# A change to a kernel

A Trainium2 kernel in Tile. Each change is traced through the code before it is run; then its result is given, and at the end why.

## The inputs

From the reference program:

~~~python
D_MODEL = 1024
BATCH = 1
SEQ = 1024
DEPTH = 2
GRID_W = 64
CTX_LEN = 256
N_MIXERS = 2
EPS = 1e-6
S5_GC = 16
S5_G = D_MODEL // S5_GC
S5_P = 64
MLA_H = 16
MLA_NOPE = 64
MLA_ROPE = 32
MLA_V = 64
MLA_QL = D_MODEL // 2
MLA_KVL = D_MODEL // 4
MLA_QK = MLA_NOPE + MLA_ROPE
ROPE_BASE = 10000.0
Q_BLOCK = 128
FFN_HIDDEN = ((8 * D_MODEL + 3 * 256 - 1) // (3 * 256)) * 256
kernel_name = 'hybrid_s5_mla_adaln_prefix_trunk'
_drawn_inputs = setup_inputs
def setup_inputs(seed: int = 0) -> dict:
    key = jax.random.key(seed)
    ks = iter(jax.random.split(key, 64))
    f32 = jnp.float32
    D = D_MODEL
    NA = (DEPTH + 1) // 2
    NB = DEPTH // 2
    def nrm(shape, scale):
        return jax.random.normal(next(ks), shape, f32) * scale
    n = jnp.arange(S5_P, dtype=f32)
    return {
        'x': nrm((BATCH, SEQ, D), 1.0),
        'c': nrm((BATCH, D), 1.0),
        'ctx': nrm((BATCH, CTX_LEN, D), 1.0),
        'c_ctx': nrm((D,), 1.0),
        'mod_w': nrm((DEPTH, D, 6 * D), 0.5 * D ** -0.5),
        'mod_b': nrm((DEPTH, 6 * D), 0.02),
        'norm_mix': 1.0 + nrm((DEPTH, D), 0.02),
        'norm_ffn': 1.0 + nrm((DEPTH, D), 0.02),
        'ffn_w_in': nrm((DEPTH, D, 2 * FFN_HIDDEN), D ** -0.5),
        'ffn_w_out': nrm((DEPTH, FFN_HIDDEN, D), FFN_HIDDEN ** -0.5),
        's5_w_in': nrm((NA, D, D), D ** -0.5),
        's5_A_re': -0.5 + nrm((NA, 2, S5_G, S5_P), 0.01),
        's5_A_im': math.pi * n + nrm((NA, 2, S5_G, S5_P), 0.01),
        's5_log_step': jax.random.uniform(next(ks), (NA, 2, S5_G), f32, math.log(1e-3), math.log(1e-1)),
        's5_B_re': nrm((NA, 2, S5_G, S5_P, S5_GC), (2 * S5_GC) ** -0.5),
        's5_B_im': nrm((NA, 2, S5_G, S5_P, S5_GC), (2 * S5_GC) ** -0.5),
        's5_C_re': nrm((NA, 2, S5_G, S5_GC, S5_P), S5_P ** -0.5),
        's5_C_im': nrm((NA, 2, S5_G, S5_GC, S5_P), S5_P ** -0.5),
        's5_D': nrm((NA, D), 1.0),
        's5_w_glu': nrm((NA, D, 2 * D), D ** -0.5),
        's5_w_out': nrm((NA, D, D), D ** -0.5),
        'mla_w_in': nrm((NB, D, MLA_QL + MLA_KVL + MLA_ROPE), D ** -0.5),
        'mla_q_a_norm': 1.0 + nrm((NB, MLA_QL), 0.02),
        'mla_kv_a_norm': 1.0 + nrm((NB, MLA_KVL), 0.02),
        'mla_w_q_b': nrm((NB, MLA_QL, MLA_H * MLA_QK), MLA_QL ** -0.5),
        'mla_w_kv_b': nrm((NB, MLA_KVL, MLA_H * (MLA_NOPE + MLA_V)), MLA_KVL ** -0.5),
        'mla_q_norm': 1.0 + nrm((NB, MLA_QK), 0.02),
        'mla_k_norm': 1.0 + nrm((NB, MLA_QK), 0.02),
        'mla_w_o': nrm((NB, MLA_H * MLA_V, D), (MLA_H * MLA_V) ** -0.5),
    }
def setup_inputs(seed=0):
    import zlib
    import numpy as np
    out = dict(_drawn_inputs(seed))
    spreads = {}
    factors = {'ctx': 7.948,
     'c_ctx': 3.31,
     'norm_mix': 8.0,
     'norm_ffn': 6.52,
     's5_A_re': 8.0,
     's5_A_im': 3.028,
     's5_log_step': 3.649,
     's5_B_re': 4.44,
     's5_B_im': 4.391,
     's5_C_re': 4.298,
     's5_C_im': 4.118,
     'mla_q_a_norm': 8.0,
     'mla_kv_a_norm': 8.0,
     'mla_w_q_b': 2.831,
     'mla_q_norm': 8.0,
     'mla_k_norm': 8.0}
    for name, (base, spread) in spreads.items():
        noise = np.random.default_rng([zlib.crc32(name.encode()), seed]).standard_normal(out[name].shape)
        drawn = base * np.exp(spread * noise) if base else spread * noise
        out[name] = __import__('jax').numpy.asarray(drawn.astype(out[name].dtype))
    for name, factor in factors.items():
        out[name] = (out[name] * factor).astype(out[name].dtype)
    return out
~~~

## The kernel

This version passes the check below. Parts that the changes do not touch are left out, as marked.

~~~python
import math
import numpy as np
import concourse.bass as bass
import concourse.tile as tile
from concourse import mybir
F32 = mybir.dt.float32
F32R = mybir.dt.float32r
I32 = mybir.dt.int32
AF = mybir.ActivationFunctionType
ALU = mybir.AluOpType
AX = mybir.AxisListType
PSUM = bass.MemoryType.PSUM
DRAM = bass.MemoryType.DRAM
D = 1024
SEQ = 1024
CTX = 256
TB = 8
JC = CTX // TB
JL = SEQ // TB
J = JC + JL
TOK = CTX + SEQ
HID = 2816
NH = HID // 128
G = 64
P = 64
C16 = 16
HEADS = 16
QK = 96
EPS = 1e-6
GRID_W = 64
ROPE = 32
ROPE_BASE = 10000.0
MAGIC = 12582912.0
TWO_PI_DOWN = 6.283185
# ... lines 35 to 38 left out
SCALE = QK ** -0.5
def _units(w):
    k, n = w.shape
    return np.ascontiguousarray(
        w.reshape(k // 128, 128, n // 128, 128).transpose(2, 1, 0, 3)).reshape(n // 128, 128, k)
def _swap_index():
    i = np.arange(ROPE).reshape(2, 2, ROPE // 4)
    return i[:, ::-1].reshape(-1)
def _rope_rows():
    half = ROPE // 2
    n = np.arange(SEQ)
    row = (n // GRID_W).astype(np.float32)
    col = (n % GRID_W).astype(np.float32)
    inv = np.float32(ROPE_BASE) ** (-np.arange(0, half, 2, dtype=np.float32) / np.float32(half))
    ang = np.stack([row[:, None] * inv, col[:, None] * inv], axis=1).astype(np.float32)
    cos, sin = np.cos(ang), np.sin(ang)
    c = np.stack([cos, cos], axis=2).reshape(SEQ, ROPE).T
    s = np.stack([-sin, sin], axis=2).reshape(SEQ, ROPE).T
    order = (8 * np.arange(JL)[None, :] + np.arange(TB)[:, None]).reshape(-1)
    return c[:, order].astype(np.float32), s[:, order].astype(np.float32)
def _constants():
    k = {}
    k["ident"] = np.eye(128, dtype=np.float32)
    idx = np.zeros((128, J), np.float32)
    j = np.arange(J)
    idx[:64] = j
    idx[64:] = np.where(j < JC, JC - 1 - j, J - 1 + JC - j)
    k["idx"] = idx
    dm = np.zeros((128, C16), np.float32)
    for p in range(128):
        if p % 32 < 16:
            dm[p, p % 32] = 1.0
    k["dmask"] = dm
    c, s = _rope_rows()
    one = np.ones((64, SEQ), np.float32)
    k["tq"] = np.stack([np.concatenate([one, c, s]), np.concatenate([c, s, one])], axis=1).reshape(128, 2 * SEQ)
    tk = np.concatenate([c, s, c, s])
    tc_ = np.concatenate([np.ones((ROPE, CTX)), np.zeros((ROPE, CTX))] * 2).astype(np.float32)
    k["tk"] = np.concatenate([tc_, tk], axis=1).astype(np.float32)
    r = np.arange(128)
    m = np.ones((128, 2 * 128), np.float32)
    m[:, 0:128] = ((r[:, None] < 64) & (r[:, None] % 32 == r[None, :] % 32))
    k["sel"] = m
    qs = np.zeros((128, 8), np.float32)
    qs[:96, 0] = 1.0
    qs[:32, 1] = 1.0
    qs[64:, 1] = 1.0
    qs[:64, 2] = 1.0
    qs[64:, 3] = 1.0
    qs[:32, 4] = 1.0
    k["rsel"] = qs
    return k
def _prepare(inp):
# ... lines 92 to 99 left out
    o["cT"] = cc.reshape(2, 8, 128).transpose(2, 1, 0).reshape(128, 16)
    mw = a["mod_w"]
    o["mw0"] = mw[0][:, :2048].reshape(8, 128, 4, 512).transpose(2, 1, 0, 3).reshape(4, 128, 4096)
    o["mt0"] = mw[0][:, 2048:].T.reshape(32, 128, D)
    o["mt1"] = mw[1].T.reshape(48, 128, D)
    o["modb"] = a["mod_b"].reshape(2, 48, 128).transpose(2, 0, 1).reshape(128, 96)
# ... lines 106 to 113 left out
    o["are"] = a["s5_A_re"][0].transpose(0, 2, 1).reshape(128, G)
    o["aim"] = a["s5_A_im"][0].transpose(0, 2, 1).reshape(128, G)
    o["ls"] = np.repeat(a["s5_log_step"][0][:, None, :], P, axis=1).reshape(128, G)
    o["bre"] = a["s5_B_re"][0].transpose(0, 2, 1, 3).reshape(128, G * C16)
    o["bim"] = a["s5_B_im"][0].transpose(0, 2, 1, 3).reshape(128, G * C16)
    o["cre"] = a["s5_C_re"][0].transpose(0, 3, 1, 2).reshape(128, G * C16)
    o["cim"] = a["s5_C_im"][0].transpose(0, 3, 1, 2).reshape(128, G * C16)
    dk = np.zeros((4, 32, 16), np.float32)
    dk[:, :16, :] = a["s5_D"][0].reshape(16, 4, 16).transpose(1, 2, 0)
    o["dk"] = dk.reshape(128, 16)
    w = a["mla_w_in"][0]
    sw = _swap_index()
# ... lines 126 to 149 left out
def trunk(tc, I, out, dbg=None):
    nc = tc.nc
    dbg = dbg or {}
    V, S, Q, T = nc.vector, nc.scalar, nc.gpsimd, nc.tensor
    dma = nc.sync.dma_start
    def mul(o, a, b, e=V):
        e.tensor_tensor(o, a, b, op=ALU.mult)
    def add(o, a, b, e=V):
        e.tensor_tensor(o, a, b, op=ALU.add)
    def sub(o, a, b, e=V):
        e.tensor_tensor(o, a, b, op=ALU.subtract)
    def ts(o, a, s1, s2, o0, o1, e=V):
        e.tensor_scalar(o, a, s1, s2, op0=o0, op1=o1)
    def copy(o, a):
        S.activation(o, a, AF.Copy)
    def split(h, l, x):
        S.activation(h, x, AF.Copy)
        V.tensor_tensor(l, x, h.bitcast(F32), op=ALU.subtract)
    opened = []
    def pool(name, bufs=1, side="left", space=None):
        kw = {} if space is None else {"space": space}
        cm = tc.tile_pool(name=name, bufs=bufs, side=side, reuse_waits="tile", **kw)
        p = cm.__enter__()
        opened.append((p, cm))
        return p
    def close(*ps):
        for p in ps:
            i = [k for k, (q, _) in enumerate(opened) if q is p][0]
            opened.pop(i)[1].__exit__(None, None, None)
    cp = pool("root")
    wp = pool("w", 3)
    dcm = tc.tile_pool(name="dr", bufs=1, space=DRAM)
    dp = dcm.__enter__()
    pp = None
    def psA():
        return pp.tile([128, 2, 512], F32, name="psA", tag="psA", bufs=2)
    def psB(n=4):
        return pp.tile([128, 512], F32, name="psB", tag="psB", bufs=n)
    def load_w(ap, n):
        raw = wp.tile([128, 1024], F32, name="wr", tag="wr")
        h = wp.tile([128, 1024], F32R, name="wh", tag="wh")
        l = wp.tile([128, 1024], F32R, name="wl", tag="wl")
        dma(raw[:, :n * 128], ap)
        split(h[:, :n * 128], l[:, :n * 128], raw[:, :n * 128])
        return h, l
    def mm3(outs, w, xs, nk):
        h, l = w
        for k in range(nk):
            wk = slice(k * 128, k * 128 + 128)
            for i, (ww, part) in enumerate(((l, 0), (h, 1), (h, 0))):
                for n, o in enumerate(outs):
                    T.matmul(o, ww[:, wk], xs(k, n)[part],
                             start=(k == 0 and i == 0), stop=(k == nk - 1 and i == 2))
    def const(name, w, p=cp):
        t = p.tile([128, w], F32, name=name)
        dma(t, I[name])
        return t
    ident = const("ident", 128)
    sel = const("sel", 256)
    ones = sel[:, 128:256]
    modb = const("modb", 96)
# ... lines 211 to 213 left out
    eps = cp.tile([128, 1], F32, name="eps")
    V.memset(eps, EPS)
    hpi = cp.tile([128, 1], F32, name="hpi")
    V.memset(hpi, math.pi / 2)
    magic = cp.tile([128, 1], F32, name="magic")
    V.memset(magic, MAGIC)
    modv = [cp.tile([128, 48, 2], F32, name=f"mod{l}") for l in range(2)]
    amul = cp.tile([128, 4, 8, 2], F32, name="amul")
    def mod_bias(l, i0, i1):
        add(modv[l][:, i0:i1, :], modv[l][:, i0:i1, :],
            modb[:, l * 48 + i0:l * 48 + i1, None].to_broadcast([128, i1 - i0, 2]))
    def mod_gain(l, half):
        i = (1 if half == 0 else 4) * 8
        n = 2 * l + half
        V.scalar_tensor_tensor(amul[:, n], modv[l][:, i:i + 8, :], 1.0,
                               gn[:, n * 8:n * 8 + 8, None].to_broadcast([128, 8, 2]),
                               op0=ALU.add, op1=ALU.mult)
    def mshift(l, half, ft, v):
        return modv[l][:, (0 if half == 0 else 24) + ft, v:v + 1]
    def mgate(l, half, ft, v):
        return modv[l][:, (16 if half == 0 else 40) + ft, v:v + 1]
    def rstd_of(p, sq_fns, dim, ncol, nsub, pst):
        acc = p.tile([128, ncol], F32, name="acc", tag="nacc", bufs=1)
        for i, f in enumerate(sq_fns):
            if i == 0:
                f(acc)
            else:
                sq = p.tile([128, ncol], F32, name="sq", tag="ns", bufs=3)
                f(sq)
                add(acc, acc, sq)
        pt = pst()
        w = ncol // nsub
        for n in range(nsub):
            T.matmul(pt[:, n, :w], ones, acc[:, n * w:n * w + w], start=True, stop=True)
        r = p.tile([128, ncol], F32, name="rst", tag="nr", bufs=1)
        S.activation(acc.rearrange("p (n w) -> p n w", n=nsub), pt[:, :nsub, :w], AF.Sqrt,
                     bias=eps, scale=1.0 / dim)
        V.reciprocal(r, acc)
        return r
    def modnorm(p, xs, ncol, nsub, ranges, l, half, outs, pst, shape=lambda t: t):
        def sqf(x):
            return lambda o: S.activation(shape(o), x, AF.Square)
        r = rstd_of(p, [sqf(x) for x in xs], D, ncol, nsub, pst)
        for ft in range(8):
            t = p.tile([128, ncol], F32, name="nt", tag="ns", bufs=3)
            mul(shape(t), xs[ft], shape(r))
            for view, v in ranges:
                ts(view(t), view(t), amul[:, 2 * l + half, ft, v:v + 1], mshift(l, half, ft, v),
                   ALU.mult, ALU.add)
            o = outs(ft)
            split(o[:, 0, :ncol], o[:, 1, :ncol], t)
    def mixed(t):
        return t.rearrange("p (t j) -> p t j", j=J)
    R0 = ((lambda t: mixed(t)[:, :, 0:JC], 1), (lambda t: mixed(t)[:, :, JC:J], 0))
    RL = ((lambda t: t, 0),)
    RC = ((lambda t: t, 1),)
    def hl_of(tiles, w):
        return lambda k, n: (tiles[k][:, 0, n * w:n * w + w], tiles[k][:, 1, n * w:n * w + w])
    ubd = [dp.tile([128, TOK], F32, name=f"ub{f}") for f in range(8)]
    ybd = [dp.tile([128, TOK], F32, name=f"yb{f}") for f in range(8)]
    ktd = [dp.tile([8, 32, 240], F32, name=f"kd{f}") for f in range(8)]
    xld = dp.tile([128, 8, SEQ], F32, name="xld")
    qd = dp.tile([HEADS, 2, 128, 2, 512], F32, name="qd")
    kd = dp.tile([HEADS, 128, 2, TOK], F32, name="kdr")
    vd = dp.tile([HEADS, 128, 10, 128], F32, name="vd")
    rkd = dp.tile([10, HEADS, 128], F32, name="rkd")
    rsd = dp.tile([HEADS, SEQ], F32, name="rsd")
    od = dp.tile([HEADS, 2, 128, 512], F32, name="od")
    pp = pool("ps0", 4, space=PSUM)
    sp = pool("s5p")
    r8 = sp.tile([128, G], F32, name="r8")
    f8 = sp.tile([128, G], F32, name="f8")
    bp = [sp.tile([128, TB, G], F32, name=n) for n in ("bpr", "bpi")]
    cpw = [sp.tile([128, TB, G], F32, name=n) for n in ("cpr", "cpi")]
    bbr = sp.tile([128, G + 1, C16], F32, name="bbr")
    bbi = sp.tile([128, G + 1, C16], F32, name="bbi")
    ccr = sp.tile([128, G, C16], F32, name="ccr")
    cni = sp.tile([128, G, C16], F32, name="cni")
    def frac(o, y, n):
        ts(n, y, MAGIC, MAGIC, ALU.add, ALU.subtract)
        sub(o, y, n)
    def trig(c, s, f, a, sign=1.0):
        S.activation(a, f, AF.Abs)
        S.activation(s, f, AF.Sin, scale=sign * TWO_PI_DOWN)
        S.activation(c, a, AF.Sin, scale=-TWO_PI_DOWN, bias=hpi)
    def mod_first(st):
        cT = st.tile([128, 8, 2], F32, name="cT")
        dma(cT.rearrange("p a b -> p (a b)"), I["cT"])
        S.activation(cT, cT, AF.Silu)
        m2 = st.tile([2, 2048], F32, name="m2")
        for n in range(4):
            pt = psB()
            for k in range(8):
                if k % 4 == 0:
                    mw = st.tile([128, 4, 512], F32, name="mw", bufs=3)
                    dma(mw.rearrange("p a b -> p (a b)"), I["mw0"][n][:, k * 512:k * 512 + 2048])
                T.matmul(pt[0:2, :], cT[:, k, :], mw[:, k % 4, :], start=k == 0, stop=k == 7)
            copy(m2[:, n * 512:n * 512 + 512], pt[0:2, :])
        pt = psB()
        for i in range(16):
            T.transpose(pt[:, 2 * i:2 * i + 2], m2[0:2, i * 128:i * 128 + 128], ident[0:2, 0:2])
        add(modv[0][:, 0:16, :], pt[:, :32].rearrange("p (a b) -> p a b", b=2),
            modb[:, 0:16, None].to_broadcast([128, 16, 2]))
        mod_gain(0, 0)
    def discretise(st):
        W = G
        def small(name, dt=F32):
            return st.tile([128, W], dt, name=name)
        are, aim, ls = small("are"), small("aim"), small("ls")
# ... lines 323 to 327 left out
        def tanh_exp(o, x):
            S.activation(t1, x, AF.Tanh, scale=0.5)
            ts(t2, t1, -1.0, 1.0, ALU.mult, ALU.add)
            V.reciprocal(t2, t2)
            ts(t1, t1, 1.0, 1.0, ALU.mult, ALU.add)
            mul(o, t1, t2)
# ... lines 334 to 353 left out
        pr = st.tile([128, 9, W], F32, name="pr")
        pi = st.tile([128, 9, W], F32, name="pi")
# ... lines 356 to 366 left out
        m1 = st.tile([128, 8, W], F32, name="m1")
        m3_ = st.tile([128, 8, W], F32, name="m3")
# ... lines 369 to 379 left out
        qr = st.tile([128, 8, W], F32, name="qr")
        qi = st.tile([128, 8, W], F32, name="qi")
# ... lines 382 to 389 left out
        for o, x in zip(bp, (qr, qi)):
            V.tensor_copy(o[0:64], x[0:64, ::-1, :])
            S.activation(o[64:128], x[64:128], AF.Copy)
        for o, x in zip(cpw, (pr, pi)):
            S.activation(o[0:64], x[0:64, 1:9], AF.Copy)
            V.tensor_copy(o[64:128], x[64:128, 8:0:-1, :])
        den, cr, ci, li = small("den"), small("cr"), small("ci"), aim
        mul(den, la, la)
        mul(t1, li, li)
# ... lines 399 to 411 left out
        gh = G // 2
        for g0 in (0, gh):
            bre = st.tile([128, gh, C16], F32, name="bre")
            bim = st.tile([128, gh, C16], F32, name="bim")
            tb = st.tile([128, gh, C16], F32, name="tb")
# ... lines 417 to 429 left out
        S.activation(cni, cni, AF.Copy, scale=-1.0)
    hp = pool("s5h", 8, "right")
    st = pool("st")
    def w_in_chunk(c, xc):
        h = []
        def outs(ft):
            o = hp.tile([128, 2, 640], F32R, name="h")
            h.append(o)
            return o
        modnorm(st, [xc[:, f] for f in range(8)], 640, 2, R0, 0, 0, outs, psA)
        return h
    def w_in_mm(c, h):
        for m in range(8):
            w = load_w(I["swi"][m], 8)
            pt = psA()
            mm3([pt[:, 0, :320], pt[:, 1, :320]], w, hl_of(h, 320), 8)
            ut = hp.tile([128, 640], F32, name="ut", bufs=2)
            copy(ut.rearrange("p (n w) -> p n w", n=2), pt[:, :, :320])
            dma(ubd[m][:, c * 640:c * 640 + 640], ut)
    def load_x(c):
        x = st.tile([128, 8, 640], F32, name="xc", bufs=1)
        for f in range(0, 8, 2):
            dma(x[:, f:f + 2], I["xT"][:, f:f + 2, c * 640:c * 640 + 640])
        return x
    x = load_x(0)
    mod_first(st)
    h = w_in_chunk(0, x)
    discretise(st)
    w_in_mm(0, h)
    h = w_in_chunk(1, load_x(1))
    w_in_mm(1, h)
    close(st, hp)
    idx = const("idx", J, sp)
    dmask = const("dmask", C16, sp)
    dk = const("dk", 16, sp)
    gp = pool("gr", 2)
    def stacks(g0):
        sh = [128, 4, TB, C16]
        def pw(t):
            return t.rearrange("p t g -> p g t")[:, g0:g0 + 4, :, None].to_broadcast(sh)
        def cf(t):
            return t[:, g0:g0 + 4, None, :].to_broadcast(sh)
        def one(name, p0, x0, p1, x1, sg, e, nb):
            a = gp.tile(sh, F32, name=name, tag=name, bufs=nb)
            u = gp.tile(sh, F32, name="su", tag="su" + ("v" if e is V else "q"), bufs=1)
            mul(a, pw(p0), cf(x0), e)
            mul(u, pw(p1), cf(x1), e)
            e.tensor_tensor(a, a, u, op=sg)
            return a
# ... lines 479 to 482 left out
        bt = []
        for x_, n in ((br_, "btr"), (bi_, "bti")):
# ... lines 485 to 487 left out
            b = gp.tile([128, 512], F32, name=n, tag=n, bufs=3)
            copy(b, pt)
            bt.append(b)
        crf = cr_.rearrange("p g t c -> p g (t c)")
        cmf = cm_.rearrange("p g t c -> p g (t c)")
        pt, pt2 = psB(), psB()
        pairs = ((bbr, crf, ccr), (bbi, cmf, cni))
        for s in range(4):
            g = g0 + s
            for lo, hi, oc, cc_ in ((0, 128, 112, None), (0, 64, 128, 0), (64, 128, 0, 16)):
                for i, (bb, cx, c0) in enumerate(pairs):
                    lh = bb[lo:hi, g:g + 2, :].rearrange("p a b -> p (a b)")
                    rh = c0[:, g, :] if cc_ is None else cx[lo:hi, s, cc_:cc_ + 112]
                    o = (pt2 if oc == 128 else pt)[32 * s:32 * s + 32]
                    T.matmul(o[:, oc:oc + (16 if cc_ is None else 112)], lh, rh,
                             start=i == 0, stop=i == 1, tile_position=(lo, 32 * s))
        kt = gp.tile([128, 240], F32, name="kt")
        copy(kt[:, 0:128], pt[:, 0:128])
        copy(kt[:, 128:240], pt2[:, 128:240])
        V.scalar_tensor_tensor(kt[:, 112:128], dmask, dk[:, g0 // 4:g0 // 4 + 1], kt[:, 112:128],
                               op0=ALU.mult, op1=ALU.add)
        dma(ktd[g0 // 8][g0 % 8:g0 % 8 + 4].rearrange("s c k -> (s c) k"), kt)
        return bt, crf, cmf
    def tables(g0):
        ty = gp.tile([128, 4, J], F32, name="ty", bufs=1)
        tn = gp.tile([128, 4, J], F32, name="tn", bufs=1)
        tcs = gp.tile([128, 4, J], F32, name="tcs")
        tsn = gp.tile([128, 4, J], F32, name="tsn")
        for i in range(4):
            S.activation(ty[:, i], idx, AF.Copy, scale=f8[:, g0 + i:g0 + i + 1])
        S.activation(tn, ty, AF.Identity, bias=magic)
        V.scalar_tensor_tensor(ty, tn, MAGIC, ty, op0=ALU.subtract, op1=ALU.subtract)
        trig(tcs, tsn, ty, tn, -1.0)
        return tcs, tsn
    sh4 = [128, 2, 2, J]
    def pair_a(g0, i0, stk, tab, ug):
        bt, crf, cmf = stk
        va = psA()
        for i in range(2):
            s = i0 + i
            for part in range(2):
                T.matmul(va[:, i, part * J:part * J + J], bt[part][:, s * 128:s * 128 + 128],
                         ug[:, (g0 + s) % 8], start=True, stop=True)
        vv = va[:, :, :2 * J].rearrange("p g (r j) -> p g r j", r=2)
        cb = tab[0][:, i0:i0 + 2]
        sb = tab[1][:, i0:i0 + 2]
        pc = gp.tile(sh4, F32, name="pc", bufs=2)
        pq = gp.tile(sh4, F32, name="pq", bufs=2)
        mul(pc, vv, cb[:, :, None, :].to_broadcast(sh4))
        mul(pq, vv, sb[:, :, None, :].to_broadcast(sh4))
        w = gp.tile([128, 2, 2, J + 1], F32, name="ww", bufs=3)
        add(w[:, 0, :, :J], pc[:, :, 0], pq[:, :, 1], Q)
        sub(w[:, 1, :, :J], pc[:, :, 1], pq[:, :, 0], Q)
        S.activation(w[64:128, :, :, J:J + 1], w[64:128, :, :, 0:1], AF.Copy)
        z = gp.tile(sh4, F32, name="zz", bufs=3)
        Q.memset(z[0:64, :, :, 0:1], 0.0)
        Q.memset(z[64:128, :, :, JC - 1:JC], 0.0)
        for part in range(2):
            for i in range(2):
                g = g0 + i0 + i
                def scan(o, x_, lo, n, init):
                    V.tensor_tensor_scan(o, r8[lo:lo + 64, g:g + 1].to_broadcast([64, n]), x_,
                                         init, op0=ALU.mult, op1=ALU.add)
                zf, zb = z[0:64, part, i], z[64:128, part, i]
                wf, wb = w[0:64, part, i], w[64:128, part, i]
                scan(zf[:, 1:J], wf[:, 0:J - 1], 0, J - 1, 0.0)
                scan(zb[:, 0:JC - 1][:, ::-1], wb[:, 1:JC][:, ::-1], 64, JC - 1, 0.0)
                scan(zb[:, JC:J][:, ::-1], wb[:, JC + 1:J + 1][:, ::-1], 64, JL, zb[:, 0:1])
        qc = gp.tile(sh4, F32, name="qc", bufs=2)
        qs = gp.tile(sh4, F32, name="qs", bufs=2)
        mul(qc, z, cb[:, None].to_broadcast(sh4))
        mul(qs, z, sb[:, None].to_broadcast(sh4))
        hs = gp.tile(sh4, F32, name="hs", bufs=3)
        sub(hs[:, 0], qc[:, 0], qs[:, 1], Q)
        add(hs[:, 1], qc[:, 1], qs[:, 0], Q)
        return hs
    def pair_b(g0, i0, stk, hs, ug, mt, gy):
        bt, crf, cmf = stk
        py = psB()
        for i in range(2):
            s = i0 + i
            gl = (g0 + s) % 8
            o = py[:, i * J:i * J + J]
            T.matmul(o, mt[:, gl], ug[:, gl], start=True, stop=False)
            T.matmul(o, crf[:, s], hs[:, 0, i], start=False, stop=False)
            T.matmul(o, cmf[:, s], hs[:, 1, i], start=False, stop=True)
        gl = (g0 + i0) % 8
        S.activation(gy[:, gl:gl + 2], py[:, :2 * J].rearrange("p (g j) -> p g j", g=2), AF.Gelu_apprx_tanh)
    for ft in range(8):
        ug = gp.tile([128, 8, J], F32, name="ug")
# ... lines 578 to 580 left out
        gy = gp.tile([128, 8, J], F32, name="gy")
        stk = [stacks(ft * 8), stacks(ft * 8 + 4)]
        mt = gp.tile([128, 8, 128], F32, name="mt")
# ... lines 584 to 594 left out
    xp = pool("x0")
    x = xp.tile([128, 8, TOK], F32, name="x")
    hl = pool("hl0", 17)
    s0 = pool("s0")
    sbc = s0.tile([128, 2, 1024], F32, name="sbc")
# ... lines 600 to 602 left out
    def mod_row(l, i, vecs=(0, 1)):
        w = wp.tile([128, 1024], F32, name="wr", tag="wr")
        dma(w, I["mt0"][i - 16] if l == 0 else I["mt1"][i])
        for v in vecs:
            scr = s0.tile([128, 1024], F32, name="scr", tag="scr", bufs=1)
            V.scalar_tensor_tensor(scr, w, 1.0, sbc[:, v, :], op0=ALU.mult, op1=ALU.mult,
                                   accum_out=modv[l][:, i, v:v + 1])
    def hlt():
        return hl.tile([128, 2, 640], F32R, name="hl", tag="hl")
    for f in range(8):
        dma(x[:, f], I["xT"][:, f])
    def resid0(m, pv, c0, half):
        for n in range(2):
            for v, js in ((1, slice(0, JC)), (0, slice(JC, J))):
                xv = mixed(x[:, m, c0 + n * 320:c0 + n * 320 + 320])[:, :, js]
                V.scalar_tensor_tensor(xv, mixed(pv[:, n])[:, :, js], mgate(0, half, m, v), xv,
                                       op0=ALU.mult, op1=ALU.add)
    def halves(t):
        return t.rearrange("p (n w) -> p n w", n=2)
    for c in range(2):
        c0 = c * 640
        gyt = []
        for ft in range(8):
            raw = s0.tile([128, 4, J], F32, name="gr", tag="gr", bufs=2)
# ... lines 627 to 633 left out
        for m in range(8):
# ... lines 635 to 640 left out
            sg = s0.tile([128, 2, 320], F32, name="sg", tag="sg", bufs=2)
# ... lines 642 to 659 left out
    if dbg.get("stop") == 2:
        dma(dbg["x"], x)
        return
    def ffn(p, hlt, l, h, nsub, w, resid_to, groups, pst, extra=lambda i: None):
        def hidden(i):
            pts = []
            for m in (i, NH + i):
                wt = load_w(I[f"fi{l}"][m], 8)
                pt = pst()
                mm3([pt[:, n, :w] for n in range(nsub)], wt, hl_of(h, w), 8)
                pts.append(pt[:, :nsub, :w])
            sg = p.tile([128, nsub, w], F32, name="sg", tag="sg", bufs=2)
            S.activation(sg, pts[0], AF.Silu)
            mul(sg, pts[1], sg)
            o = hlt()
            split(o[:, 0].rearrange("p (n w) -> p n w", n=nsub),
                  o[:, 1].rearrange("p (n w) -> p n w", n=nsub), sg)
            extra(i)
            return o
        def project(i0, tiles):
            n_ = len(tiles)
            for m in range(8):
                wt = load_w(I[f"fo{l}"][m][:, i0 * 128:(i0 + n_) * 128], n_)
                pt = pst()
                mm3([pt[:, n, :w] for n in range(nsub)], wt, hl_of(tiles, w), n_)
                resid_to(m, pt[:, :nsub, :w], i0 + n_ == NH)
        i0 = 0
        pend = None
        for gsz in groups:
            tiles = [hidden(i0)]
            if pend:
                project(*pend)
            for i in range(1, gsz):
                tiles.append(hidden(i0 + i))
            pend = (i0, tiles)
            i0 += gsz
        project(*pend)
    for c in range(2):
        h = []
        def houts(ft):
            o = hlt()
            h.append(o)
            return o
# ... lines 703 to 722 left out
    if dbg.get("stop") == 3:
        dma(dbg["x"], x)
        return
# ... lines 726 to 729 left out
    pp = pool("ps1", 8, space=PSUM)
    def psN():
        return psB(8).rearrange("p (n w) -> p n w", n=1)
    qa = pool("qa", 1, "right")
    scq = cp.tile([128, HEADS, 8], F32, name="scq")
    rsum = cp.tile([128, HEADS, 8], F32, name="rsum")
    qan = [qa.tile([128, 2, SEQ], F32R, name=f"qan{k}") for k in range(4)]
    ckn = qa.tile([128, 2, 2, TOK], F32R, name="ckn")
    krot = qa.tile([128, TOK], F32, name="krot")
    pess = qa.tile([128, 10], F32, name="pess")
# ... lines 740 to 742 left out
    for ci_, (c0, ncol) in enumerate(((0, 256), (256, 512), (768, 512))):
        nt = TB if ci_ == 0 else 4
        h = []
        def houts(ft):
            o = mp.tile([128, 2, 512], F32R, name="hm", tag="hm", bufs=9)
            h.append(o)
            return o
# ... lines 750 to 755 left out
        def proj(m):
            wt = load_w(I["wi"][m], 8)
            pt = psB(8)
            mm3([pt[:, :ncol]], wt, lambda k, n: (h[k][:, 0, :ncol], h[k][:, 1, :ncol]), 8)
            return pt[:, :ncol]
        def low_rank(ms, dim, g0, dst):
            raws = []
            for m in ms:
                pt = proj(m)
                t = mp.tile([128, 512], F32, name="lr", tag="lr", bufs=5)[:, :ncol]
                copy(t, pt)
                raws.append(t)
            r = rstd_of(mp, [(lambda o, t=t: S.activation(o, t, AF.Square)) for t in raws], dim, ncol, 1, psN)
            for i, t in enumerate(raws):
                V.scalar_tensor_tensor(t, t, gm[:, g0 + i:g0 + i + 1], r, op0=ALU.mult, op1=ALU.mult)
                split(*dst(i), t)
        low_rank((4, 5), 256, 8, lambda i: (ckn[:, i, 0, c0:c0 + ncol], ckn[:, i, 1, c0:c0 + ncol]))
        pt = proj(6)
        sq = mp.tile([128, 512], F32, name="sq", tag="ns", bufs=3)[:, :ncol]
        S.activation(sq, pt, AF.Square)
        pk = mp.tile([128, 512], F32, name="lr", tag="lr", bufs=5)[:, :ncol]
# ... lines 777 to 789 left out
    tq = mp.tile([128, 2, SEQ], F32, name="tq")
    dma(tq.rearrange("p a b -> p (a b)"), I["tq"])
    kss = mp.tile([128, 10, HEADS], F32, name="kss")
    kraw = []
    for hp_ in range(8):
        wt = load_w(I["wk"][hp_], 2)
        kr = mp.tile([128, TOK], F32, name=f"kraw{hp_}")
        kraw.append(kr)
        pss = psB(8)
        for c0, ncol in ((0, 512), (512, 512), (1024, 256)):
# ... lines 800 to 803 left out
            sq = mp.tile([128, 512], F32, name="sq", tag="sq", bufs=3)
# ... lines 805 to 810 left out
    S.activation(kss, kss, AF.Sqrt, bias=eps, scale=1.0 / QK)
    V.reciprocal(kss, kss)
    rt = mp.tile([128, 2, 128], F32, name="rt")
    ksf = kss.rearrange("p a b -> p (a b)")
    pt = psB(8)
# ... lines 816 to 821 left out
    def values_proj(hg):
        wt = load_w(I["wv"][hg], 4)
        vt = mp.tile([128, 10, 4, 128], F32R, name="vt", bufs=1)
# ... lines 825 to 837 left out
    def keys_out(hp_):
        rb = mp.tile([128, TOK], F32, name="rb", bufs=1)
        rw = mp.tile([128, TOK], F32, name="rw", bufs=1)
# ... lines 841 to 848 left out
        for lo, t in ((0, rb), (64, rw)):
            o = mp.tile([128, 2, TOK], F32R, name="ko", bufs=1)
# ... lines 851 to 854 left out
    def queries_out(hd):
# ... lines 856 to 858 left out
        for hf in range(2):
# ... lines 860 to 862 left out
            sq = mp.tile([128, 512], F32, name="sq", tag="sq", bufs=3)
            S.activation(sq, pt, AF.Square)
            qf = mp.tile([128, 512], F32, name="qf", bufs=2)
            V.scalar_tensor_tensor(qf, pt, gm[:, par:par + 1], tq[:, par, cs_], op0=ALU.mult, op1=ALU.mult)
            qt = mp.tile([128, 2, 512], F32R, name="qt", bufs=2)
# ... lines 868 to 879 left out
    S.activation(scq, scq, AF.Sqrt, bias=eps, scale=1.0 / QK)
# ... lines 881 to 884 left out
    pp = pool("ps2", 2, space=PSUM)
    at = pool("at")
    kv = {}
    def load_kv(hd):
        kt = at.tile([128, 2, TOK], F32R, name="kt", bufs=2)
        dma(kt.bitcast(F32), kd[hd])
        vt = at.tile([128, 10, 128], F32R, name="vt", bufs=2)
        dma(vt.bitcast(F32), vd[hd])
        kv[hd] = kt, vt
    def scores(hd, i, qt):
        kt = kv[hd][0]
        pa = pp.tile([128, 3, 512], F32, name="psS", tag="psS", bufs=2)
# ... lines 897 to 901 left out
        mx = at.tile([128, 2], F32, name="mx", bufs=4)
# ... lines 903 to 905 left out
        p = at.tile([128, TOK], F32, name="p", bufs=10)
        S.activation(p, flat, AF.Exp, bias=mx[:, 1:2], scale=sc, accum_out=rsum[:, hd, i:i + 1])
        return p
    def key_tile(u, k):
        hd, ps, _ = u
        tp = pp.tile([128, 512], F32, name="psT", tag="psT", bufs=1)
        for b in range(4):
            T.transpose(tp[:, b * 128:b * 128 + 128], ps[b][:, k * 128:k * 128 + 128], ident)
        pf = at.tile([128, 512], F32, name="pf", bufs=5)
        ph_ = at.tile([128, 512], F32R, name="ph", bufs=5)
        pl_ = at.tile([128, 512], F32R, name="pl", bufs=5)
        copy(pf, tp)
        V.tensor_copy(ph_, pf)
        sub(pl_, pf, ph_.bitcast(F32), Q)
        return ph_, pl_
    units = [(hd, hf) for hd in range(HEADS) for hf in range(2)]
    def new_unit(n):
        hd, hf = units[n]
        if hf == 0 and hd + 1 < HEADS:
            load_kv(hd + 1)
        qt = at.tile([128, 2, 512], F32R, name="qt", bufs=3)
        dma(qt.bitcast(F32), qd[hd, hf])
        return hd, [], qt
# ... lines 929 to 932 left out
    for n, (hd, hf) in enumerate(units):
        nxt = new_unit(n + 1) if n + 1 < len(units) else None
        po = pp.tile([128, 512], F32, name="psO", tag="psO", bufs=1)
        pend = []
        def pv(k, hl_):
            for part in range(2):
                T.matmul(po, kv[hd][1][:, k], hl_[part], start=k == 0 and part == 0, stop=k == 9 and part == 1)
# ... lines 940 to 948 left out
        ot = at.tile([128, 512], F32, name="ot", bufs=2)
# ... lines 950 to 954 left out
    pt = pp.tile([128, 512], F32, name="psT", tag="psT", bufs=1)
    T.transpose(pt[:, 0:128], rsf, ident)
    rt = at.tile([128, 128], F32, name="rt", bufs=1)
# ... lines 958 to 960 left out
    pp = pool("ps3", 8, space=PSUM)
    xp = pool("x1")
    hl = pool("hl1", 18)
    s1 = pool("s1")
    x = xp.tile([128, 8, SEQ], F32, name="xl")
    def hlt1():
        return hl.tile([128, 2, 512], F32R, name="hl", tag="hl")
    for f in range(8):
        dma(x[:, f], xld[:, f])
    for c in range(2):
        cs_ = slice(c * 512, c * 512 + 512)
        ot = []
        for f in range(8):
            oa = s1.tile([128, 512], F32, name="oa", bufs=2)
            ob = s1.tile([128, 512], F32, name="ob", bufs=2)
            rb = s1.tile([128, 512], F32, name="rb", bufs=2)
# ... lines 977 to 992 left out
    if dbg.get("stop") == 4:
        dma(dbg["x"], x)
        return
    for c in range(2):
        cs_ = slice(c * 512, c * 512 + 512)
        h = []
        def houts1(ft):
            o = hlt1()
            h.append(o)
            return o
        modnorm(s1, [x[:, f, cs_] for f in range(8)], 512, 1, RL, 1, 1, houts1, psN)
        def resid1(m, pv_, last, cs_=cs_):
            V.scalar_tensor_tensor(x[:, m, cs_], pv_[:, 0], mgate(1, 1, m, 0), x[:, m, cs_],
                                   op0=ALU.mult, op1=ALU.add)
            if last:
                dma(out[:, m, cs_], x[:, m, cs_])
        ffn(s1, hlt1, 1, h, 1, 512, resid1, (6, 6, 5, 5), psN)
    close(s1, hl, xp, pp, wp, cp)
    dcm.__exit__(None, None, None)
def kernel(**inputs):
    import concourse.bacc as _bacc
    import concourse.tile as _tile
    from concourse.bass_utils import run_bass_kernel_spmd as _run
    arrays = {f"in_{n}": v for n, v in _prepare(inputs).items()}
    nc = _bacc.Bacc("TRN2", target_bir_lowering=False, num_devices=1)
    I = {n[3:]: nc.dram_tensor(n, v.shape, mybir.dt.from_np(v.dtype), kind="ExternalInput").ap()
         for n, v in arrays.items()}
    out = nc.dram_tensor("out", (128, 8, SEQ), F32, kind="ExternalOutput").ap()
    with _tile.TileContext(nc) as tc:
        trunk(tc, I, out)
    r = _run(nc, [arrays], core_ids=[0])
    o = np.asarray(r.results[0]["out"])
    return np.ascontiguousarray(
        o.transpose(2, 1, 0).reshape(TB, JL, D).transpose(1, 0, 2).reshape(1, SEQ, D))
~~~

## The check

Each version is built for the chip and then run in the instruction-level simulator with its race detector on. The run must end, and the outputs must be finite and agree with the reference within bounds. A version can fail by a data race, a semaphore race, a deadlock, NaN or inf, wrong values, a read of memory that it has not written, or a refusal by the build. The simulator fills memory that was never written with NaN and refuses most reads of bytes that still belong to an earlier tile. Tile gives a tile its slot at its first write; tiles of one tag take their slots in the order in which the code first writes them, while other ready work may be reordered; a deadlock over slots is found when the kernel is built.

## Change 1, to the kernel above

~~~diff
--- before.py
+++ after.py
@@ -59,11 +59,9 @@
 def _constants():
     k = {}
     k["ident"] = np.eye(128, dtype=np.float32)
-    idx = np.zeros((128, J), np.float32)
     j = np.arange(J)
-    idx[:64] = j
-    idx[64:] = np.where(j < JC, JC - 1 - j, J - 1 + JC - j)
-    k["idx"] = idx
+    steps = np.stack([j, np.where(j < JC, JC - 1 - j, J - 1 + JC - j)]).astype(np.float32)
+    k["idx"] = np.broadcast_to(steps.reshape(1, 2 * J), (128, 2 * J))
     dm = np.zeros((128, C16), np.float32)
     for p in range(128):
         if p % 32 < 16:
@@ -99,7 +97,7 @@
     o["cc"] = cc
     o["cT"] = cc.reshape(2, 8, 128).transpose(2, 1, 0).reshape(128, 16)
     mw = a["mod_w"]
-    o["mw0"] = mw[0][:, :2048].reshape(8, 128, 4, 512).transpose(2, 1, 0, 3).reshape(4, 128, 4096)
+    o["mw0"] = mw[0][:, :2048].reshape(8, 128, 2048)
     o["mt0"] = mw[0][:, 2048:].T.reshape(32, 128, D)
     o["mt1"] = mw[1].T.reshape(48, 128, D)
     o["modb"] = a["mod_b"].reshape(2, 48, 128).transpose(2, 0, 1).reshape(128, 96)
@@ -111,15 +109,18 @@
     o["swi"] = _units(a["s5_w_in"][0])
     o["swg"] = _units(a["s5_w_glu"][0])
     o["swo"] = _units(a["s5_w_out"][0])
-    o["are"] = a["s5_A_re"][0].transpose(0, 2, 1).reshape(128, G)
-    o["aim"] = a["s5_A_im"][0].transpose(0, 2, 1).reshape(128, G)
-    o["ls"] = np.repeat(a["s5_log_step"][0][:, None, :], P, axis=1).reshape(128, G)
-    o["bre"] = a["s5_B_re"][0].transpose(0, 2, 1, 3).reshape(128, G * C16)
-    o["bim"] = a["s5_B_im"][0].transpose(0, 2, 1, 3).reshape(128, G * C16)
-    o["cre"] = a["s5_C_re"][0].transpose(0, 3, 1, 2).reshape(128, G * C16)
-    o["cim"] = a["s5_C_im"][0].transpose(0, 3, 1, 2).reshape(128, G * C16)
-    dk = np.zeros((4, 32, 16), np.float32)
-    dk[:, :16, :] = a["s5_D"][0].reshape(16, 4, 16).transpose(1, 2, 0)
+    def states(v, perm):
+        v = v.reshape((2, G // 2, 2) + v.shape[2:]).transpose(perm)
+        return v.reshape(128, -1)
+    o["are"] = states(a["s5_A_re"][0], (2, 3, 1, 0))
+    o["aim"] = states(a["s5_A_im"][0], (2, 3, 1, 0))
+    o["ls"] = states(np.repeat(a["s5_log_step"][0][:, :, None], P, axis=2), (2, 3, 1, 0))
+    o["bre"] = states(a["s5_B_re"][0], (2, 3, 1, 0, 4))
+    o["bim"] = states(a["s5_B_im"][0], (2, 3, 1, 0, 4))
+    o["cre"] = states(a["s5_C_re"][0], (2, 4, 1, 0, 3))
+    o["cim"] = states(a["s5_C_im"][0], (2, 4, 1, 0, 3))
+    dk = np.zeros((2, 2, 32, 16), np.float32)
+    dk[:, :, :16, :] = a["s5_D"][0].reshape(16, 2, 2, 16).transpose(2, 1, 3, 0)
     o["dk"] = dk.reshape(128, 16)
     w = a["mla_w_in"][0]
     sw = _swap_index()
@@ -300,18 +301,20 @@
         cT = st.tile([128, 8, 2], F32, name="cT")
         dma(cT.rearrange("p a b -> p (a b)"), I["cT"])
         S.activation(cT, cT, AF.Silu)
-        m2 = st.tile([2, 2048], F32, name="m2")
+        m2 = st.tile([128, 512], F32, name="m2")
+        pts = [psB() for _ in range(4)]
+        for k in range(8):
+            mw = st.tile([128, 2048], F32, name="mw", bufs=2)
+            dma(mw, I["mw0"][k])
+            for n in range(4):
+                T.matmul(pts[n][32 * n:32 * n + 2, :], cT[:, k, :], mw[:, n * 512:n * 512 + 512],
+                         start=k == 0, stop=k == 7, tile_position=(0, 32 * n))
         for n in range(4):
-            pt = psB()
-            for k in range(8):
-                if k % 4 == 0:
-                    mw = st.tile([128, 4, 512], F32, name="mw", bufs=3)
-                    dma(mw.rearrange("p a b -> p (a b)"), I["mw0"][n][:, k * 512:k * 512 + 2048])
-                T.matmul(pt[0:2, :], cT[:, k, :], mw[:, k % 4, :], start=k == 0, stop=k == 7)
-            copy(m2[:, n * 512:n * 512 + 512], pt[0:2, :])
+            copy(m2[32 * n:32 * n + 2], pts[n][32 * n:32 * n + 2, :])
         pt = psB()
         for i in range(16):
-            T.transpose(pt[:, 2 * i:2 * i + 2], m2[0:2, i * 128:i * 128 + 128], ident[0:2, 0:2])
+            r = slice(32 * (i // 4), 32 * (i // 4) + 2)
+            T.transpose(pt[:, 2 * i:2 * i + 2], m2[r, (i % 4) * 128:(i % 4) * 128 + 128], ident[r, r])
         add(modv[0][:, 0:16, :], pt[:, :32].rearrange("p (a b) -> p a b", b=2),
             modb[:, 0:16, None].to_broadcast([128, 16, 2]))
         mod_gain(0, 0)
@@ -387,12 +390,14 @@
         mul(m1, pi[:, 0:8], c8b)
         mul(m3_, pr[:, 0:8], s8b)
         sub(qi, m1, m3_)
+        def by_d(t, d):
+            return t.rearrange("p t (r d) -> p t r d", d=2)[:, :, :, d]
         for o, x in zip(bp, (qr, qi)):
-            V.tensor_copy(o[0:64], x[0:64, ::-1, :])
-            S.activation(o[64:128], x[64:128], AF.Copy)
+            V.tensor_copy(by_d(o, 0), by_d(x, 0)[:, ::-1])
+            copy(by_d(o, 1), by_d(x, 1))
         for o, x in zip(cpw, (pr, pi)):
-            S.activation(o[0:64], x[0:64, 1:9], AF.Copy)
-            V.tensor_copy(o[64:128], x[64:128, 8:0:-1, :])
+            copy(by_d(o, 0), by_d(x, 0)[:, 1:9])
+            V.tensor_copy(by_d(o, 1), by_d(x, 1)[:, 8:0:-1])
         den, cr, ci, li = small("den"), small("cr"), small("ci"), aim
         mul(den, la, la)
         mul(t1, li, li)
@@ -409,8 +414,8 @@
         mul(ci, ci, den)
         Q.memset(bbr[:, G], 0.0)
         Q.memset(bbi[:, G], 0.0)
-        gh = G // 2
-        for g0 in (0, gh):
+        gh = G // 4
+        for g0 in range(0, G, gh):
             bre = st.tile([128, gh, C16], F32, name="bre")
             bim = st.tile([128, gh, C16], F32, name="bim")
             tb = st.tile([128, gh, C16], F32, name="tb")
@@ -430,13 +435,19 @@
         S.activation(cni, cni, AF.Copy, scale=-1.0)
     hp = pool("s5h", 8, "right")
     st = pool("st")
-    def w_in_chunk(c, xc):
+    def w_in_stats(xc):
+        r = rstd_of(st, [(lambda o, f=f: S.activation(o, xc[:, f], AF.Square)) for f in range(8)], D, 640, 2, psA)
+        for f in range(8):
+            mul(xc[:, f], xc[:, f], r, (V, Q)[f % 2])
+    def w_in_apply(xc):
         h = []
-        def outs(ft):
+        for f in range(8):
+            t = xc[:, f]
+            for view, v in R0:
+                ts(view(t), view(t), amul[:, 0, f, v:v + 1], mshift(0, 0, f, v), ALU.mult, ALU.add)
             o = hp.tile([128, 2, 640], F32R, name="h")
+            split(o[:, 0], o[:, 1], t)
             h.append(o)
-            return o
-        modnorm(st, [xc[:, f] for f in range(8)], 640, 2, R0, 0, 0, outs, psA)
         return h
     def w_in_mm(c, h):
         for m in range(8):
@@ -447,19 +458,22 @@
             copy(ut.rearrange("p (n w) -> p n w", n=2), pt[:, :, :320])
             dma(ubd[m][:, c * 640:c * 640 + 640], ut)
     def load_x(c):
-        x = st.tile([128, 8, 640], F32, name="xc", bufs=1)
+        x = st.tile([128, 8, 640], F32, name="xc", bufs=2)
         for f in range(0, 8, 2):
             dma(x[:, f:f + 2], I["xT"][:, f:f + 2, c * 640:c * 640 + 640])
         return x
     x = load_x(0)
+    w_in_stats(x)
     mod_first(st)
-    h = w_in_chunk(0, x)
+    h = w_in_apply(x)
     discretise(st)
+    x = load_x(1)
+    w_in_stats(x)
     w_in_mm(0, h)
-    h = w_in_chunk(1, load_x(1))
+    h = w_in_apply(x)
     w_in_mm(1, h)
     close(st, hp)
-    idx = const("idx", J, sp)
+    idx = const("idx", 2 * J, sp)
     dmask = const("dmask", C16, sp)
     dk = const("dk", 16, sp)
     gp = pool("gr", 2)
@@ -492,18 +506,25 @@
         cmf = cm_.rearrange("p g t c -> p g (t c)")
         pt, pt2 = psB(), psB()
         pairs = ((bbr, crf, ccr), (bbi, cmf, cni))
-        for s in range(4):
-            g = g0 + s
-            for lo, hi, oc, cc_ in ((0, 128, 112, None), (0, 64, 128, 0), (64, 128, 0, 16)):
-                for i, (bb, cx, c0) in enumerate(pairs):
-                    lh = bb[lo:hi, g:g + 2, :].rearrange("p a b -> p (a b)")
-                    rh = c0[:, g, :] if cc_ is None else cx[lo:hi, s, cc_:cc_ + 112]
-                    o = (pt2 if oc == 128 else pt)[32 * s:32 * s + 32]
-                    T.matmul(o[:, oc:oc + (16 if cc_ is None else 112)], lh, rh,
-                             start=i == 0, stop=i == 1, tile_position=(lo, 32 * s))
+        for gi in range(2):
+            rows = slice(64 * gi, 64 * gi + 64)
+            for prl in range(2):
+                slot = 32 * (2 * gi + prl)
+                o = (pt, pt2)[gi][slot:slot + 32]
+                pos = (64 * gi, slot)
+                for d, oc, c0 in ((0, 128, 0), (1, 0, 16)):
+                    q = 2 * prl + d
+                    for i, (bb, cx, _) in enumerate(pairs):
+                        T.matmul(o[:, oc:oc + 112], bb[rows, g0 + q:g0 + q + 2, :].rearrange("p a b -> p (a b)"),
+                                 cx[rows, q, c0:c0 + 112], start=i == 0, stop=i == 1, tile_position=pos)
+                for i in range(4):
+                    q = 2 * prl + i // 2
+                    bb, _, c0 = pairs[i % 2]
+                    T.matmul(o[:, 112:128], bb[rows, g0 + q:g0 + q + 2, :].rearrange("p a b -> p (a b)"),
+                             c0[rows, g0 + q, :], start=i == 0, stop=i == 3, tile_position=pos)
         kt = gp.tile([128, 240], F32, name="kt")
-        copy(kt[:, 0:128], pt[:, 0:128])
-        copy(kt[:, 128:240], pt2[:, 128:240])
+        copy(kt[0:64], pt[0:64, :240])
+        copy(kt[64:128], pt2[64:128, :240])
         V.scalar_tensor_tensor(kt[:, 112:128], dmask, dk[:, g0 // 4:g0 // 4 + 1], kt[:, 112:128],
                                op0=ALU.mult, op1=ALU.add)
         dma(ktd[g0 // 8][g0 % 8:g0 % 8 + 4].rearrange("s c k -> (s c) k"), kt)
@@ -514,7 +535,7 @@
         tcs = gp.tile([128, 4, J], F32, name="tcs")
         tsn = gp.tile([128, 4, J], F32, name="tsn")
         for i in range(4):
-            S.activation(ty[:, i], idx, AF.Copy, scale=f8[:, g0 + i:g0 + i + 1])
+            S.activation(ty[:, i], idx[:, (i % 2) * J:(i % 2) * J + J], AF.Copy, scale=f8[:, g0 + i:g0 + i + 1])
         S.activation(tn, ty, AF.Identity, bias=magic)
         V.scalar_tensor_tensor(ty, tn, MAGIC, ty, op0=ALU.subtract, op1=ALU.subtract)
         trig(tcs, tsn, ty, tn, -1.0)
@@ -523,11 +544,12 @@
     def pair_a(g0, i0, stk, tab, ug):
         bt, crf, cmf = stk
         va = psA()
-        for i in range(2):
-            s = i0 + i
+        for d in range(2):
             for part in range(2):
-                T.matmul(va[:, i, part * J:part * J + J], bt[part][:, s * 128:s * 128 + 128],
-                         ug[:, (g0 + s) % 8], start=True, stop=True)
+                for gi in range(2):
+                    c0 = (i0 + d) * 128 + 64 * gi
+                    T.matmul(va[64 * gi:64 * gi + 64, d, part * J:part * J + J], bt[part][:, c0:c0 + 64],
+                             ug[:, (g0 + i0 + gi) % 8], start=True, stop=True, tile_position=(0, 64 * gi))
         vv = va[:, :, :2 * J].rearrange("p g (r j) -> p g r j", r=2)
         cb = tab[0][:, i0:i0 + 2]
         sb = tab[1][:, i0:i0 + 2]
@@ -538,21 +560,18 @@
         w = gp.tile([128, 2, 2, J + 1], F32, name="ww", bufs=3)
         add(w[:, 0, :, :J], pc[:, :, 0], pq[:, :, 1], Q)
         sub(w[:, 1, :, :J], pc[:, :, 1], pq[:, :, 0], Q)
-        S.activation(w[64:128, :, :, J:J + 1], w[64:128, :, :, 0:1], AF.Copy)
+        copy(w[:, :, 1, J:J + 1], w[:, :, 1, 0:1])
         z = gp.tile(sh4, F32, name="zz", bufs=3)
-        Q.memset(z[0:64, :, :, 0:1], 0.0)
-        Q.memset(z[64:128, :, :, JC - 1:JC], 0.0)
+        Q.memset(z[:, :, 0, 0:1], 0.0)
+        Q.memset(z[:, :, 1, JC - 1:JC], 0.0)
         for part in range(2):
-            for i in range(2):
-                g = g0 + i0 + i
-                def scan(o, x_, lo, n, init):
-                    V.tensor_tensor_scan(o, r8[lo:lo + 64, g:g + 1].to_broadcast([64, n]), x_,
-                                         init, op0=ALU.mult, op1=ALU.add)
-                zf, zb = z[0:64, part, i], z[64:128, part, i]
-                wf, wb = w[0:64, part, i], w[64:128, part, i]
-                scan(zf[:, 1:J], wf[:, 0:J - 1], 0, J - 1, 0.0)
-                scan(zb[:, 0:JC - 1][:, ::-1], wb[:, 1:JC][:, ::-1], 64, JC - 1, 0.0)
-                scan(zb[:, JC:J][:, ::-1], wb[:, JC + 1:J + 1][:, ::-1], 64, JL, zb[:, 0:1])
+            def scan(o, x_, d, n, init):
+                V.tensor_tensor_scan(o, r8[:, g0 + i0 + d:g0 + i0 + d + 1].to_broadcast([128, n]), x_,
+                                     init, op0=ALU.mult, op1=ALU.add)
+            zf, zb, wf, wb = z[:, part, 0], z[:, part, 1], w[:, part, 0], w[:, part, 1]
+            scan(zf[:, 1:J], wf[:, 0:J - 1], 0, J - 1, 0.0)
+            scan(zb[:, 0:JC - 1][:, ::-1], wb[:, 1:JC][:, ::-1], 1, JC - 1, 0.0)
+            scan(zb[:, JC:J][:, ::-1], wb[:, JC + 1:J + 1][:, ::-1], 1, JL, zb[:, 0:1])
         qc = gp.tile(sh4, F32, name="qc", bufs=2)
         qs = gp.tile(sh4, F32, name="qs", bufs=2)
         mul(qc, z, cb[:, None].to_broadcast(sh4))
@@ -563,16 +582,16 @@
         return hs
     def pair_b(g0, i0, stk, hs, ug, mt, gy):
         bt, crf, cmf = stk
-        py = psB()
-        for i in range(2):
-            s = i0 + i
-            gl = (g0 + s) % 8
-            o = py[:, i * J:i * J + J]
-            T.matmul(o, mt[:, gl], ug[:, gl], start=True, stop=False)
-            T.matmul(o, crf[:, s], hs[:, 0, i], start=False, stop=False)
-            T.matmul(o, cmf[:, s], hs[:, 1, i], start=False, stop=True)
-        gl = (g0 + i0) % 8
-        S.activation(gy[:, gl:gl + 2], py[:, :2 * J].rearrange("p (g j) -> p g j", g=2), AF.Gelu_apprx_tanh)
+        for gi in range(2):
+            rows = slice(64 * gi, 64 * gi + 64)
+            gl = (g0 + i0 + gi) % 8
+            o = psB()[:, :J]
+            T.matmul(o, mt[:, (g0 % 8) + 2 * gi + i0 // 2], ug[:, gl], start=True, stop=False)
+            for i in range(4):
+                d, cx = i // 2, (crf, cmf)[i % 2]
+                T.matmul(o, cx[rows, i0 + d], hs[rows, i % 2, d], start=False, stop=i == 3,
+                         tile_position=(64 * gi, 0))
+            S.activation(gy[:, gl], o, AF.Gelu_apprx_tanh)
     for ft in range(8):
         ug = gp.tile([128, 8, J], F32, name="ug")
         src = ubd[ft].rearrange("(g c) (t j) -> t c g j", g=8, t=TB)
~~~

### Trace

1. The diff, hunk by hunk.
- `_constants`: `idx` becomes [128, 2J] = 320 columns, forward steps then backward steps, on all partitions.
- `_prepare`: `mw0` becomes [8, 128, 2048]. `states` puts partition = (group parity gi, p), column = (pair r, direction d). `dk` is reordered.
- `mod_first`: four `psB` tiles live together, column-tiled matmuls, `m2` [128, 512], transposes reading partitions 0, 32, 64, 96.
- `discretise`: `by_d` strided copies; `gh` = 16.
- `w_in_stats` / `w_in_apply`: norm in place on `xc`, half the multiplies on GpSimd; `xc` gets `bufs=2`; call order changes.
- `stacks`: 24 matmuls reordered into `pt`, `pt2` by row tile; new `kt` copies.
- `tables`: `idx` slice by `i % 2`.
- `pair_a`: column-tiled matmuls into `va`, scans on 128 partitions.
- `pair_b`: one `psB` per group, a full-array matmul followed by four row-tiled ones.

2. SBUF space in `st`, per partition.
- `xc`: 20 KiB becomes 40 KiB.
- `mw`: 3×8 KiB becomes 2×8 KiB.
- `m2`: 8 KiB becomes 2 KiB.
- `bre`, `bim`, `tb`: 3×2 KiB becomes 3×1 KiB.
- Net: +20 −8 −6 −3 = +3 KiB. The total cannot be formed, because `discretise` is partly left out. In `sp`, `idx` grows by 640 bytes.

3. `psB` slots in `mod_first`. `psA` holds 2×2 banks and `psB` 4, which makes 8 banks. `pts[0..3]` are first written at k=0, in order n=0..3, and take all four slots. The fifth `psB` waits for `pts[0]`, whose last reader is `copy(m2[0:2], ...)`. That copy depends only on the k=7 matmul, so no cycle forms. Each bank holds one accumulation group, opened by `start=k == 0`. `mw` with `bufs=2`: the k=2 load waits on the four k=0 matmuls, which need nothing later.

4. Values in `mod_first`. `mw0[k]` is rows 128k..128k+127, as `cT[:, k, :]` needs. `pts[n]` partitions 32n..32n+1 hold columns 512n onward. The transposes read:
- i=0: `m2[0:2, 0:128]`.
- i=6: `m2[32:34, 256:384]`, modulation columns 768..895 = 6·128.
- i=15: `m2[96:98, 384:512]`, columns 1920..2047.

Only the written rows of `m2` are read, and `ident[r, r]` is a 2×2 identity.

5. Which array rows do those transposes use, and which bank do they write?
- The operands `m2[r, ...]` and `ident[r, r]` start at partition 0 for i=0..3, 32 for i=4..7, 64 for i=8..11 and 96 for i=12..15.
- The Trainium skill, TensorE: Matmul & The Clock Gate, states that a transpose is a matmul whose row tile must match the operands' start partition, and that matmuls in different row groups run concurrently.
- All 16 outputs go to `pt[:, 2 * i:2 * i + 2]`, one tile, one bank, all 128 partitions.
- So i=3 (row tile 0) and i=4 (row tile 32) are neighbours on the TensorE queue and write the same bank and quadrants. The same holds for 7/8 and 11/12.
- The Trainium skill, PSUM — Partial Sum Buffer, states that different row tiles may not access one bank at the same time, that software must synchronise them, and that such writes collide.

Does anything separate them? No other engine's instruction stands between i=3 and i=4. Their byte ranges are disjoint. Queue order gives in-order start and finish, not exclusion. Transpose 4 waits for the ScalarE copy of `m2[32:34]`, which says nothing about transpose 3 having finished. Before the change all 16 transposes used rows 0:2. This is a bank conflict that nothing orders.

The calls carry no `tile_position`. Whether the builder derives it for a start at partition 96 is not in the printed lines, so a refusal there cannot be excluded or asserted.

6. Norm path. `w_in_stats` reads `xc` for the squares, then multiplies in place. The GpSimd operands `xc[:, f]` and `r` are both SBUF, which is legal. `amul[:, 0]` and `modv[0][:, 0:16]` are written in `mod_first`, before `w_in_apply`. Tag `nr` has one slot; chunk 1's `r` waits on chunk 0's multiplies, issued earlier. Tag `h` has 8 slots. Chunk 1's splits wait on `w_in_mm(0, h)`, which is written before them and whose `load_w` splits precede them on ScalarE and VectorE. `psA` serves both stats and projection, with each reader issued before reuse. No cycle appears.

7. `states` layout. `A_re` (d, r, gi, p) with perm (2,3,1,0) gives rows (gi, p), columns 2r+d. `C` (d, r, gi, c, p) with (2,4,1,0,3) gives rows (gi, p), columns (r, d, c). `by_d(o, 0)` is reversed for `bp` and `by_d(o, 1)` for `cpw`, mirroring the old partition halves; both halves of each tile are written.

8. `stacks`, g0=0.
- gi=0: slots 0 and 32 in `pt`, rows 0:64. gi=1: slots 64 and 96 in `pt2`, rows 64:128. Each row tile has its own bank.
- Per slot, columns 128:240 (d=0), 0:112 (d=1) and 112:128 (four terms) are three groups that each close before the next `start`. A `start` clears bits, not data.
- `kt[0:64]` reads `pt[0:64, :240]`, all written; likewise `pt2[64:128, :240]`.
- At g0=60, q=3 reads `bb[rows, 63:65]`; column 64 was set by `Q.memset(bbr[:, G], 0.0)`.
- Slot 2gi+prl holds group g0+2prl+gi. `dk` (block, prl, gi, c) transposed by (2,1,3,0) gives rows (gi, prl, c), which agrees. `mt[:, (g0 % 8) + 2 * gi + i0 // 2]` picks slot 2gi+prl with prl = i0/2.
- The `bt` and `mt` fills are left out.

9. `pair_a`. With i0=2, d=1, gi=1: `c0` = 448, so columns 448:512 of `bt`, and `ug` group g0+3. Both column tiles read rows 0:128 and write disjoint quadrants, which is allowed. `w[:, :, 1, J]` is written before the third scan reads it; the forward scan stops at J−1. `z` is covered: d=0 by the memset of column 0 plus columns 1:160, d=1 by columns 0:31, 31 and 32:160. `tables` column i has d = i % 2, as g0 is a multiple of 4.

10. `pair_b`. Each group has a separate `psB`, so the row tiles 0 and 64 use different banks. Within one bank a full-array matmul is followed by 64-row matmuls whose rows overlap it. For that pairing across tiling modes the Trainium skill does not say whether it collides; it stays a secondary risk. The sum covers `mt·ug` plus both directions, real and imaginary.

11. Weighing. The index changes trace as consistent, slots form no cycle, and space grows by about 3 KiB against an unknown total. The fault that follows from printed lines is step 5: transposes from four row tiles into the single bank `pt`, present in every schedule and met early, in `mod_first`. A build refusal over space or the partition-96 transpose would come earlier but rests on unseen lines. The forecast is a PSUM bank conflict reported by the race detector.

Verdict before the run: it fails with a data race (chance of passing: 20 in 100).

### Result

The version failed with a data race.

~~~text
PsumBankConflict: PSUM bank conflict (core 0): PE WRITE(psB_239) and the earlier PE WRITE(psB_239) both use PSUM bank 4, partitions 0-31, and nothing orders them: the earlier instruction is PE instruction #38 and engine PE is only synchronized with PE instructions through #32. PSUM collision: two Tensor Engine matmuls from different row tiles (stationary operands at SBUF partitions 0 and 32, tiling mode 32x128) write the same PSUM bank quadrant (partitions 0-127 and 0-127) without ordering. The PE array runs different row tiles of one tiling mode concurrently; on trn2 this is NRT error 1004 (PSUM_COLLISION) at 4 or more fp32 columns per matmul and silently wrong sums at 1-2 columns.
Prior Instruction I-243 :  PE Matmult out=[dt.float32@psB_239_set+6:[[512, 128], [1, 2]]] in=[dt.float32@ident_63_set:[[128, 2], [1, 2]], dt.float32@m2_182_set+384:[[512, 2], [1, 128]]] start_tensor_calc=True stop_tensor_calc=True is_transpose=True tile_size=(32, 128) tile_position=(0, 0) 
Current Instruction I-244 :  PE Matmult wait:S[Activation_49]>=26 out=[dt.float32@psB_239_set+8:[[512, 128], [1, 2]]] in=[dt.float32@ident_63_set+4128:[[128, 2], [1, 2]], dt.float32@m2_182_set+16384:[[512, 2], [1, 128]]] start_tensor_calc=True stop_tensor_calc=True is_transpose=True tile_size=(32, 128) tile_position=(32, 0) 
~~~

## Trying a fix

Step 5 found it. I-243 and I-244 are transposes i=3 and i=4: `m2` row tiles 0 and 32, both writing `psB_239`, bank 4, at columns 6 and 8. The row-tiled `m2` needs one bank per row tile.

~~~diff
--- before.py
+++ after.py
@@ -312,10 +312,11 @@
         for n in range(4):
             copy(m2[32 * n:32 * n + 2], pts[n][32 * n:32 * n + 2, :])
-        pt = psB()
-        for i in range(16):
-            r = slice(32 * (i // 4), 32 * (i // 4) + 2)
-            T.transpose(pt[:, 2 * i:2 * i + 2], m2[r, (i % 4) * 128:(i % 4) * 128 + 128], ident[r, r])
-        add(modv[0][:, 0:16, :], pt[:, :32].rearrange("p (a b) -> p a b", b=2),
-            modb[:, 0:16, None].to_broadcast([128, 16, 2]))
+        for n in range(4):
+            pt = psB()
+            r = slice(32 * n, 32 * n + 2)
+            for i in range(4):
+                T.transpose(pt[:, 2 * i:2 * i + 2], m2[r, i * 128:i * 128 + 128], ident[r, r])
+            add(modv[0][:, 4 * n:4 * n + 4, :], pt[:, :8].rearrange("p (a b) -> p a b", b=2),
+                modb[:, 4 * n:4 * n + 4, None].to_broadcast([128, 4, 2]))
         mod_gain(0, 0)
     def discretise(st):
~~~

Each of the four row tiles gets its own `psB` bank, and four adds fill the same 16 columns of `modv[0]`. The four new tiles reuse the slots of `pts` after copies written earlier, so no slot cycle forms; SBUF use is unchanged. The main risk is a later fault the stop hid, such as the mixed tiling in `pair_b` or a left-out `mt` line. The kernel before the change already mixed 128-row and 64-row matmuls in one bank. Chance of passing: 84 in 100.

The patched version passed the check.

The run confirms that the patched version builds and agrees with the reference; it was not run on a chip. The patch cures the fault: each row tile's transposes now write their own `psB` tile, and the change's row-tiled `m2` stays. It gives up the single result tile, with four `add` calls where one stood. "needs one bank per row tile" is too strong: ordering between the row tiles would also do.

## Why change 1 failed

The rule comes from the PSUM page that step 5 names: different row tiles must not write one bank at once, and software must order them. Before the change every transpose read `m2[0:2, ...]` and `ident[0:2, 0:2]`, a single row tile, for which queue order was enough.

A chip could be harmed: that page gives silently wrong sums for matmuls of 1-2 columns, and these write 2; this transpose case is not run on a chip.

The trace in hindsight. Step 5 decided it, naming the pair, the shared bank and the ScalarE wait that does not order them.

Step 1 has a false count: "24 matmuls reordered". Each `stacks` call had 4·3·2 = 24 and now issues 2·2·(4+4) = 32.

The failing version already built, which settles the space doubt of step 2 and the partition-96 doubt of step 5: the row tile was derived without a `tile_position` in the call. Steps 2 and 8 rested partly on left-out lines of `discretise`, `stacks` and the `mt` fill; the pass bears out their use here.

The secondary risk of step 10 in `pair_b` stands unchanged in the patched version: the checker accepts it, and on a chip it is not run.

To carry over. When a change moves the operands of matmuls or PE transposes to different start partitions (0, 32, 64, 96), list the row tile and the PSUM bank of every TensorE instruction that no wait separates from them, not only of the next one. Two row tiles of one tiling mode writing one bank quadrant need ordering beyond queue order, even when their columns are disjoint.
